# A change to a kernel

A Trainium2 kernel in raw Bass. Each change is traced through the code before it is run; then its result is given, and at the end why.

## The inputs

From the reference program:

~~~python
D_MODEL = 1024
BATCH = 1
SEQ = 512
DEPTH = 2
DEC_BATCH = 1
DEC_SEQ = 512
PAST_LEN = 128
GRID_W = 64
EPS = 1e-6
MLA_HEADS = 8
QK_NOPE = 64
QK_ROPE = 32
V_DIM = 64
Q_LORA = 256
KV_LORA = 256
ROPE_THETA = 10000.0
ATTN_BLOCK = 128
MLA_WIDTH = MLA_HEADS * V_DIM
NA_HEADS = 8
NA_DIM = 64
NA_WIN_H = 8
NA_WIN_W = 16
NA_WIDTH = NA_HEADS * NA_DIM
MIX0_WIDTH = MLA_WIDTH + NA_WIDTH
IN0_SIZES = (Q_LORA, KV_LORA, QK_ROPE, NA_WIDTH, NA_WIDTH, NA_WIDTH, MIX0_WIDTH)
IN0_WIDTH = sum(IN0_SIZES)
ML_HEADS = 4
ML_INNER = 2 * D_MODEL
ML_DIM = ML_INNER // ML_HEADS
ML_CONV = 5
QKV_BLOCK = 4
QKV_NB = ML_INNER // QKV_BLOCK
ML_CHUNK = 128
N_EVEN = (DEPTH + 1) // 2
N_ODD = DEPTH // 2
kernel_name = 'hybrid_mla_natten_mlstm_encoder'
~~~

The reference program's inputs, by name, type and shape:

~~~text
x_prompt: float32 [1, 512, 1024]
x_sample: float32 [1, 512, 1024]
c_prompt: float32 [1, 1024]
c_sample: float32 [1, 1024]
g_norm: float32 [2, 1024]
w_ada: float32 [2, 1024, 3072]
b_ada: float32 [2, 3072]
g_final: float32 [1024]
w_in0: float32 [1, 1024, 3104]
g_qlat: float32 [1, 256]
g_kvlat: float32 [1, 256]
w_uq: float32 [1, 256, 768]
w_ukv: float32 [1, 256, 1024]
na_rpb: float32 [1, 8, 15, 31]
w_out0: float32 [1, 1024, 1024]
w_in1: float32 [1, 1024, 4096]
conv_w: float32 [1, 5, 2048]
conv_b: float32 [1, 2048]
w_q: float32 [1, 512, 4, 4]
w_k: float32 [1, 512, 4, 4]
w_v: float32 [1, 512, 4, 4]
w_gate: float32 [1, 6144, 16]
b_gate: float32 [1, 16]
g_mh: float32 [1, 2048]
skip: float32 [1, 2048]
w_out1: float32 [1, 2048, 1024]
~~~

## The kernel

This version passes the check below. Parts that the changes do not touch are left out, as marked.

~~~python
import concourse.bass as bass
from concourse import mybir
F32 = mybir.dt.float32
F32R = mybir.dt.float32r
ALU = mybir.AluOpType
ACT = mybir.ActivationFunctionType
AX = mybir.AxisListType
P = 128
D = 1024
T = 512
G = 2
DC = D // P
TM = T // P
EPS = 1e-6
LAT = 256
HEADS = 8
NOPE, ROPE, VD = 64, 32, 64
QK = NOPE + ROPE
NA_D = 64
GRID_W = 64
ROWS = T // GRID_W
WIN_W = 16
INNER = 2048
IC = INNER // P
ML_H = 4
HC = IC // ML_H
ML_D = INNER // ML_H
TAPS = 5
NEG = -1e30
RPB_R, RPB_C = 15, 31
PADW = 128
BANDS = 14
VA = dict(c=(0, 16), gn=(16, 32), bada=(32, 80), gfin=(80, 88), gq=(88, 90), gkv=(90, 92), convb=(92, 108))
VB = dict(convw=(0, 80), gmh=(80, 96), skip=(96, 112))
CONST = {}
_at = 0
for _n, _w in (("ident", P), ("perm", P), ("ones", P), ("cos", T), ("sin", T), ("dmf", P), ("dmb", P),
               ("sel", 8 * P), ("band", GRID_W), ("blk", 32), ("mf", 1), ("mb", 1), ("eps", 1), ("one", 1), ("mhalf", 1)):
    CONST[_n] = (_at, _at + _w)
    _at += _w
CONST_W = _at
B_LAT, B_NAQK, B_NAV, B_KR = 0, 4, 12, 16
B_GATE, B_OUT0 = 17, 25
B_XM, B_Z, B_OUT1 = 33, 49, 65
B_END = 81
SLOTS = 3
PAIRS = 2
def trunk(nc, xs, vec_srcs, w_ada, w_in0, w_uq, w_ukv, rpb, w_out0, w_in1, w_q, w_k, w_v, w_gate, b_gate,
          w_out1, const_in, out):
    a_rows = nc.dram_tensor("a_rows", (2 * ML_H, T), F32, kind="Internal").ap()
    rpb_pad = nc.dram_tensor("rpb_pad", (HEADS * RPB_R, PADW), F32, kind="Internal").ap()
    sems = {}
    def sem(name):
        if name not in sems:
            sems[name] = nc.alloc_semaphore(name)
        return sems[name]
    free = [0]
    nc.alloc_sbuf_tensor("arena", [P, 53200], F32)
    arena_at = nc.sbuf_base - 4 * 53200
    def take(n, at=None):
        lo = free[0] if at is None else at
        if at is None:
            free[0] += (n + 7) // 8 * 8
        assert lo + n <= 53200, (lo, n)
        return nc.alloc_sbuf_tensor_at(f"at_{lo}_{n}", [P, n], F32, offset=arena_at + 4 * lo)[:, :]
    def chunks(ap, w):
        return ap.rearrange("p (c w) -> p c w", w=w)
    def take_r(name, n, at=None):
        lo = free[0] if at is None else at
        if at is None:
            free[0] += n
        assert lo + n <= 53200, (name, lo, n)
        return nc.alloc_sbuf_tensor_at(name, [P, n], F32R, offset=arena_at + 4 * lo)[:, :]
    const = take(CONST_W)
    def cst(name, rows=P):
        a, b = CONST[name]
        return const[0:rows, a:b]
    ident = cst("ident")
    vecA, vecB = take(P), take(P)
    mod = take(2 * 24 * G).rearrange("p (l c g) -> p l c g", l=2, g=G)
    scl = take(2 * DC * G).rearrange("p (l c g) -> p l c g", l=2, g=G)
    rsx = take(TM * G).rearrange("p (m g) -> p m g", g=G)
    rsg = take(TM)
    modg = take(2 * 24).rearrange("p (l c) -> p l c", l=2)
    sclg = take(2 * DC).rearrange("p (l c) -> p l c", l=2)
    bif = take(2)
    Gt = chunks(take(IC * P), P)
    BDv = chunks(take(IC * P), P)
    Weff = chunks(take(2 * IC * 40), 40)
    xT = chunks(take(DC * T), T)
    htmp_lo = free[0]
    htmp = chunks(take(2 * T), T)
    rstd = take(T)
    yrs = take(TM)
    warm = take(1)
    whi = take_r("w_hi", PAIRS * DC * P).rearrange("p (s k n) -> p s k n", s=PAIRS, k=DC)
    wlo = take_r("w_lo", PAIRS * DC * P).rearrange("p (s k n) -> p s k n", s=PAIRS, k=DC)
    ring_lo = free[0]
    wring = take(SLOTS * DC * P).rearrange("p (s k n) -> p s k n", s=SLOTS, k=DC)
    acc_lo = free[0]
    acc = take(T)
    LAYER = free[0]
    def at_layer():
        free[0] = LAYER
    at_layer()
    rowsA, rowsB = take(P), take(P)
    siluc = take(DC * G)
    padt = take(PADW)
    rpbt = take(32)
    Araw = take(3 * 64).rearrange("p (w c i) -> p w c i", w=3, i=4)
    X = take(3 * IC * P).rearrange("p (w c m) -> p w c m", w=3, m=P)
    wg = chunks(take(3 * IC * 16), 16)
    ada_w = chunks(take(4 * 3 * D), 3 * D)
    modrow = take(3 * D)
    x1 = chunks(take(D), D)
    xsq = htmp.rearrange("p c w -> p (c w)")
    ssx = take(TM * G).rearrange("p (m g) -> p m g", g=G)
    PROLOGUE_END = free[0]
    at_layer()
    uq = chunks(take(2 * 768), 768)
    ukv = chunks(take(2 * 1024), 1024)
    lat = chunks(take(4 * T), T)
    kr = take(T)
    Pt = chunks(take(3 * T, at=LAYER), T)
    PT = chunks(take(2 * T, at=LAYER + 3 * T), T)
    T2 = chunks(take(2 * 896, at=LAYER + 5 * T), 896)
    sb = chunks(take(2 * T, at=LAYER + 5 * T + 2 * 896), T)
    sq = chunks(take(2 * T), T)
    lnv = take(T)
    n_lo = free[0]
    naq = chunks(take(4 * T), T)
    nak = chunks(take(4 * T), T)
    nav = chunks(take(4 * T), T)
    k_lo = free[0]
    kcat = chunks(take(8 * T), T)
    vmla = chunks(take(4 * T), T)
    nmx = take(64)
    rsum = take(64)
    rinv = take(64)
    q_lo = free[0]
    qcat = chunks(take(8 * T), T)
    otok = chunks(take(4 * D), D)
    sg0 = chunks(take(2 * T, at=LAYER), T)
    otmp = chunks(take(2 * T, at=LAYER + 2 * T), T)
    o_lo = q_lo + 8 * T
    xin = chunks(take(4 * D, at=53200 - 4 * D), D)
    assert PROLOGUE_END <= 53200 - 4 * D
    t0 = chunks(take(3 * T, at=o_lo), T)
    t1 = chunks(take(3 * T, at=o_lo + 3 * T), T)
    lsq = chunks(take(4 * T, at=q_lo), T)
    dg = take(T, at=q_lo)
    navT = chunks(take(2 * T, at=n_lo + 3 * 4 * T + 8 * T), T)
    lnl = chunks(take(2 * T, at=q_lo + 4 * T), T)
    lrs = chunks(take(2 * T, at=q_lo + 6 * T), T)
    qpe = chunks(take(2 * T, at=o_lo + 6 * T), T)
    def pair(name, hi_at, lo_at, n=DC):
        return (chunks(take_r(name + "_hi", n * T, at=hi_at), T), chunks(take_r(name + "_lo", n * T, at=lo_at), T))
    h_A = pair("h_a", k_lo, o_lo)
    h_D = pair("h_d", n_lo, n_lo + DC * T)
    o_D = pair("o_d", n_lo + 2 * DC * T, q_lo)
    assert n_lo + 3 * DC * T <= q_lo
    at_layer()
    xm = chunks(take(IC * T), T)
    xc = chunks(take(IC * T), T)
    L1 = free[0]
    h_E = pair("h_e", L1, L1 + DC * T)
    free[0] = L1 + 2 * DC * T
    yconv = chunks(take(2 * T, at=free[0]), T)
    sq1 = chunks(take(2 * T), T)
    sg1 = chunks(take(2 * T), T)
    lnv1 = take(T)
    utmp = htmp
    u_H = pair("u_h", LAYER, LAYER + IC * T, n=IC)
    Vs = pair("v_g", L1, L1 + 4 * T, n=4)
    kks = pair("kk_g", L1 + 8 * T, L1 + 12 * T, n=4)
    pts = pair("pt_g", L1 + 8 * T, L1 + 12 * T, n=4)
    Pn = chunks(take(4 * T, at=L1 + 16 * T), T)
    gA = take(T, at=L1 + 20 * T)[0:8, :]
    xcs = pair("xc_g", L1 + 21 * T, L1 + 25 * T, n=4)
    assert L1 + 29 * T <= 53200
    Dm = chunks(take(4 * T, at=ring_lo), T)
    Am = chunks(take(2 * T, at=ring_lo + 4 * T), T)
    Abc = chunks(take(2 * T, at=htmp_lo), T)
    g_rows = [take(T, at=L1 + (16 + n) * T) for n in range(4)] + [take(T, at=ring_lo + n * T) for n in range(2)]
    free[0] = acc_lo
    cols = take(64).rearrange("p (m k r) -> p m k r", m=4, k=2)
    den = chunks(take(8), 2)
    bnst = take(4 * 6)
    mv = take(8).rearrange("p (m k) -> p m k", k=2)
    hrs = take(8)
    hln = take(8)
    yst = chunks(take(4 * D, at=LAYER), D)
    PS = [nc.alloc_psum_tensor(f"ps{n}", [P, T], F32) for n in range(8)]
    def ps(n):
        return PS[n][:, :]
    def va(name, n=0):
        return vecA[:, VA[name][0] + n:VA[name][0] + n + 1]
    def vb(name, n=0):
        return vecB[:, VB[name][0] + n:VB[name][0] + n + 1]
    def w_src(b):
        def cut(w, lo, n=P):
            return w[:, lo:lo + n].rearrange("(k p) n -> p k n", p=P)
        if b < B_NAQK:
            return cut(w_in0, b * P)
        if b < B_KR:
            return cut(w_in0, 544 + (b - B_NAQK) * P)
        if b == B_KR:
            return cut(w_in0, 512)
        if b < B_OUT0:
            return cut(w_in0, 2080 + (b - B_GATE) * P)
        if b < B_XM:
            return cut(w_out0, (b - B_OUT0) * P)
        if b < B_Z:
            return cut(w_in1, (b - B_XM) * P)
        if b < B_OUT1:
            return cut(w_in1, INNER + (b - B_Z) * P)
        j, half = divmod(b - B_OUT1, 2)
        return cut(w_out1[half * D:(half + 1) * D, :], j * P)
    streamed = [SLOTS]
    def first_weights(sp):
        for b in range(SLOTS):
# ... lines 222 to 248 left out
    ADA = 2 * DC
    with nc.Block() as block:
        @block.sync
        def _(sp):
            sp.dma_start(const, const_in[:, :]).then_inc(sem("p_const"), 16)
            for k, (tile, row, src) in enumerate(vec_srcs):
                t = rowsA if tile == 0 else rowsB
                n = src.shape[0]
                sp.wait_ge(sem("p_zero"), 2)
                sp.dma_start(t[row:row + n, :], src).then_inc(sem("p_rows"), 16)
            for m in range(TM):
                sp.dma_start(xin[:, m], xs[0, m * P:(m + 1) * P, :]).then_inc(sem("x_in"), 16)
            for b in range(ADA):
                l, k = divmod(b, DC)
                if b >= 4:
                    sp.wait_ge(sem("p_ada_used"), b - 3)
                sp.dma_start(ada_w[:, b % 4], w_ada[l, k * P:(k + 1) * P, :]).then_inc(sem(f"p_w{b % 4}"), 16)
            first_weights(sp)
# ... lines 267 to 345 left out
        def _(act):
            act.wait_ge(sem("p_vec"), 1)
            act.activation(siluc.rearrange("p (k g) -> p g k", g=G),
                           vecA[:, 0:16].rearrange("p (g k) -> p g k", g=G), ACT.Silu).then_inc(sem("p_silu"), 1)
            act.wait_ge(sem("x_in"), 16 * TM)
            for n in range(G * TM):
                g_, m = divmod(n, TM)
                if n:
                    act.wait_ge(sem("p_ssx"), n)
                if g_:
                    act.wait_ge(sem("p_x1"), 16 * (m + 1))
                act.activation(xsq, x1[:, 0] if g_ else xin[:, m], ACT.Square, accum_out=ssx[:, m, g_:g_ + 1])\
                    .then_inc(sem("p_ssx"), 1)
            for b in range(PAIRS):
                act_split_first(act, b)
# ... lines 361 to 437 left out
    def dve_h(dve, n, l, h):
        for c in range(DC + 1):
            if c < DC:
                if n == 0:
                    dve.wait_ge(sem("xT_copied"), c + 1)
                if c >= 2:
                    dve.wait_ge(sem("h_lo"), DC * n + c - 1)
                dve.scalar_tensor_tensor(htmp[:, c % 2], xT[:, c], sclg[:, l, c:c + 1], rstd, ALU.mult, ALU.mult)\
                    .then_inc(sem("h_scaled"), 1)
            if c >= 1:
# ... lines 448 to 453 left out
    def act_h(act, n, l, h, which=range(DC)):
# ... lines 455 to 479 left out
    with nc.Fori(0, G) as g:
        with nc.Block() as block:
            @block.sync
            def _(sp):
                stream_weights(sp, 3)
                for k in range(2):
                    for dst, w, a, e in ((uq[:, k, 0:512], w_uq, 0, NOPE), (uq[:, k, 512:768], w_uq, NOPE, QK),
                                         (ukv[:, k, 0:512], w_ukv, 0, NOPE), (ukv[:, k, 512:1024], w_ukv, NOPE, NOPE + VD)):
                        src = w[k * P:(k + 1) * P, :].rearrange("p (h d) -> p h d", h=HEADS)[:, :, a:e]
                        sp.dma_start(dst.rearrange("p (h d) -> p h d", h=HEADS), src).then_inc(sem("up_in"), 16)
                stream_weights(sp, B_GATE)
# ... lines 491 to 547 left out
            def dve_copy(o, i, s):
                return nc.vector.tensor_scalar(o, i, s, None, ALU.mult)
# ... lines 550 to 583 left out
            def act_x(act, c):
                act.wait_ge(sem("xT_full"), c + 1)
                act.activation(xT[:, c], ps(c % 4), ACT.Copy).then_inc(sem("xT_copied"), 1)
            @block.scalar
            def _(act):
                for c in range(3):
                    act_x(act, c)
                for c in range(DC):
                    if c + 3 < DC:
                        act_x(act, c + 3)
                    act_h(act, 0, 0, h_A, (c,))
                for b in range(B_GATE):
                    if b % 2:
                        act_split(act, b + PAIRS)
                        continue
                    if b == B_NAQK + 2:
                        for c in range(4):
                            act.wait_ge(sem("a_ev_dve" if c % 2 else "a_ev_act"), c // 2 + 1)
                            act.activation(lsq[:, c], lat[:, c], ACT.Square).then_inc(sem("lat_sq"), 1)
                    if b == B_NAV:
                        for n in range(2):
                            act.wait_ge(sem("lat_ms"), n + 1)
                            act.activation(lnl[:, n], ps(5 + n), ACT.Ln, bias=cst("eps"), scale=1.0 / LAT)\
                                .then_inc(sem("lat_ln"), 1)
                        for n in range(2):
                            act.wait_ge(sem("lat_ln"), n + 1)
                            act.activation(lrs[:, n], lnl[:, n], ACT.Exp, scale=-0.5).then_inc(sem("lat_rstd"), 1)
                    act.wait_ge(sem("blk_done"), b + 1)
                    if b >= B_NAV + 2:
                        evacuate_nav(act, act_copy, b - 2)
                    evacuate(act_copy, b).then_inc(sem("a_ev_act"), 1)
                    act_split(act, b + PAIRS)
        QS = QK ** -0.5
        J_KR, J_QPE, J_QN, J_QR, J_KN, J_V, J_END = 0, 1, 3, 7, 9, 13, 17
# ... lines 618 to 621 left out
            def _(act):
                for n in range(2):
                    act.wait_ge(sem("b_full"), J_QPE + n + 1)
                    act.activation(qpe[:, n], b_bank(J_QPE + n), ACT.Copy, scale=QS).then_inc(sem("b_act"), 1)
                for p in range(4):
                    act.wait_ge(sem("b_full"), J_QN + p + 1)
                    for e in range(2):
                        act.activation(qcat[0:64, 2 * p + e], b_bank(J_QN + p)[64 * e:64 * e + 64], ACT.Copy, scale=QS)\
                            .then_inc(sem("b_act"), 1)
                act.wait_ge(sem("b_kpe"), 1)
                for h in range(1, HEADS):
                    act.activation(kcat[64:96, h], kcat[64:96, 0], ACT.Copy).then_inc(sem("b_kpes"), 1)
            @block.vector
            def _(dve):
                dve.wait_ge(sem("b_full"), J_KR + 1)
                dve.tensor_tensor(t1[0:32, 2], b_bank(J_KR)[0:32], cst("sin", 32), ALU.mult).then_inc(sem("b_t1"), 1)
                dve.wait_ge(sem("b_t1"), 1)
                dve.wait_ge(sem("b_t0"), 1)
                dve.tensor_tensor(kcat[64:96, 0], t0[0:32, 2], t1[0:32, 2], ALU.add).then_inc(sem("b_kpe"), 1)
                for k in range(2):
                    dve.wait_ge(sem("b_full"), J_QR + k + 1)
                    dve.tensor_tensor(t1[:, k], b_bank(J_QR + k), cst("sin"), ALU.mult).then_inc(sem("b_t1"), 1)
                for h in range(HEADS):
                    k, lo = h // 4, 32 * (h % 4)
                    dve.wait_ge(sem("b_t1"), 2 + k)
                    dve.wait_ge(sem("b_t0"), 2 + k)
                    dve.tensor_tensor(qcat[64:96, h], t0[lo:lo + 32, k], t1[lo:lo + 32, k], ALU.add)\
                        .then_inc(sem("b_qr"), 1)
                for p in range(4):
                    dve.wait_ge(sem("b_full"), J_KN + p + 1)
                    for e in range(2):
                        dve.tensor_copy(kcat[0:64, 2 * p + e], b_bank(J_KN + p)[64 * e:64 * e + 64])\
                            .then_inc(sem("b_kn"), 1)
                for m in range(TM):
                    dve.wait_ge(sem("b_full"), J_V + m + 1)
                    dve.tensor_copy(vmla[:, m], b_bank(J_V + m)).then_inc(sem("b_v"), 1)
            @block.gpsimd
            def _(pool):
                pool.tensor_tensor(t0[0:32, 2], kr[0:32, :], cst("cos", 32), ALU.mult).then_inc(sem("b_t0"), 1)
                for k in range(2):
                    pool.wait_ge(sem("b_act"), k + 1)
                    pool.tensor_tensor(t0[:, k], qpe[:, k], cst("cos"), ALU.mult).then_inc(sem("b_t0"), 1)
            @block.sync
            def _(sp):
                sp.sem_clear(sem("x_in"))
                for name in ("w_first", "w_hi_first", "w_lo_first"):
                    sp.sem_clear(sem(name))
                stream_weights(sp, B_GATE)
# ... lines 670 to 702 left out
        UN = 2 * HEADS * TM
        with nc.Block() as block:
            SB = (0, 1, 6, 7)
            LT, LV = 2, 4
            @block.sync
            def _(sp):
                for h in range(HEADS):
                    if h >= 2:
                        sp.wait_ge(sem("c_bias"), TM * (h - 1))
                    for rr in range(2):
                        src = bass.AP(tensor=rpb_pad.tensor, offset=h * RPB_R * PADW + (1 - rr) * PADW,
                                      ap=[[1, GRID_W], [PADW, BANDS], [1, GRID_W]])
                        sp.dma_start(T2[64 * rr:64 * rr + 64, h % 2].rearrange("p (e k) -> p e k", k=GRID_W), src)\
                            .then_inc(sem(f"t2_in{h % 2}"), 16)
                stream_weights(sp, B_GATE)
            @block.gpsimd
            def _(pool):
                band = cst("band").unsqueeze(1).to_broadcast([P, BANDS, GRID_W])
                for h in range(HEADS):
                    pool.wait_ge(sem(f"t2_in{h % 2}"), 32 * (h // 2 + 1))
                    t = T2[:, h % 2].rearrange("p (e k) -> p e k", k=GRID_W)
                    pool.tensor_tensor(t, t, band, ALU.add).then_inc(sem("t2_ready"), 1)
# ... lines 725 to 790 left out
            def _(act):
                for i in range(UN + LT):
                    if i < UN:
                        act.wait_ge(sem("c_max"), i + 1)
                        if i >= 3:
                            act.wait_ge(sem("c_t"), i - 2)
                        src = ps(SB[i % 4]) if i < UN // 2 else sb[:, i % 2]
                        act.activation(Pt[:, i % 3], src, ACT.Exp, bias=nmx[:, i:i + 1],
                                       accum_out=rsum[:, i:i + 1]).then_inc(sem("c_exp"), 1)
                    if i >= LT:
                        j = i - LT
                        act.wait_ge(sem("c_t"), j + 1)
                        if j >= 2:
                            act.wait_ge(sem("c_pv"), j - 1)
                        act.activation(PT[:, j % 2], ps(2 + j % 2), ACT.Copy).then_inc(sem("c_ptc"), 1)
        def residual(n, b0, kblocks, src, l, sqb, src_ready):
            def on_pe(pe):
# ... lines 808 to 825 left out
                for m in range(TM):
                    for k, part in enumerate((acc, sqb[:, (DC - 1) % 2])):
                        last = pe.matmul(ps(0)[:, m:m + 1], part[:, m * P:(m + 1) * P], cst("ones")[:, 0:1],
                                         start=(k == 0), stop=(k == 1))
                last.then_inc(sem("ms_full"), 1)
            def on_dve(dve):
                for j in range(DC):
                    for q in range(kblocks):
                        dve_split(dve, b0 + kblocks * j + q + PAIRS)
                    dve.wait_ge(sem("blk_done"), b0 + kblocks * (j + 1))
                    dve.scalar_tensor_tensor(xT[:, j], ps(4 + j % 4), modg[:, l, 16 + j:17 + j], xT[:, j],
                                             ALU.mult, ALU.add).then_inc(sem("x_upd"), 1)
            def on_act(act):
                for j in range(DC):
# ... lines 840 to 842 left out
                    if j >= 2:
                        act.wait_ge(sem("sq_added"), (DC - 1) * (n - 1) + j - 1)
                    act.activation(sqb[:, j % 2], xT[:, j], ACT.Square).then_inc(sem("sq_done"), 1)
                    if l == 1:
                        act.wait_ge(sem("sq_done"), DC * l + j + 1)
                        act.activation(xT[:, j], xT[:, j], ACT.Copy, scale=va("gfin", j)).then_inc(sem("x_gfin"), 1)
            return on_pe, on_dve, on_act
        with nc.Block() as block:
            d_pe, d_dve, d_act = residual(1, B_OUT0, 1, o_D, 0, sq, "d_o")
            @block.sync
            def _(sp):
                stream_weights(sp, B_XM)
            @block.gpsimd
            def _(pool):
                pool_squares(pool, 1, sq)
            @block.tensor
            def _(pe):
                for c in range(DC):
                    if c >= 2:
                        pe.wait_ge(sem("d_tmp"), c - 1)
                    for m in range(TM):
                        pe.transpose(ps(c % 2)[:, m * P:(m + 1) * P], otok[:, m, c * P:(c + 1) * P], ident)
                    if c == 1:
                        pe_project_two(pe, B_GATE, (ps(2), ps(3)), h_D, 1)
                    if c >= 2:
                        pe_project(pe, B_GATE + c, ps(2 + c % 2), h_D)
                d_pe(pe)
            @block.scalar
            def _(act):
                act_h(act, 1, 0, h_D)
                for c in range(DC):
                    act.wait_ge(sem("blk_done"), B_GATE + c + 1)
                    act.activation(sg0[:, c % 2], ps(2 + c % 2), ACT.Silu).then_inc(sem("d_sg"), 1)
                    act_split(act, B_GATE + c + PAIRS)
                    act.wait_ge(sem("d_tmp"), c + 1)
                    act.activation(o_D[0][:, c], otmp[:, c % 2], ACT.Copy).then_inc(sem("d_hi"), 1)
                d_act(act)
            @block.vector
            def _(dve):
                dve_h(dve, 1, 0, h_D)
                for c in range(DC):
                    dve.wait_ge(sem("d_sg"), c + 1)
                    if c >= 2:
                        dve.wait_ge(sem("d_o"), c - 1)
                    dve.tensor_tensor(otmp[:, c % 2], ps(c % 2), sg0[:, c % 2], ALU.mult).then_inc(sem("d_tmp"), 1)
                    dve_split(dve, B_GATE + c + PAIRS)
                    dve.wait_ge(sem("d_hi"), c + 1)
                    dve.tensor_tensor(o_D[1][:, c], otmp[:, c % 2], o_D[0][:, c].bitcast(F32), ALU.subtract)\
                        .then_inc(sem("d_o"), 1)
                d_dve(dve)
        E_BANK, GATE_BANK = 4, 7
# ... lines 894 to 932 left out
        def pe_gates(pe, c):
            pe.wait_ge(sem("e_xc"), c + 1)
            for a, src in ((0, xc), (1, xm)):
                last = pe.matmul(ps(GATE_BANK)[0:40], Weff[:, 2 * c + a], src[:, c],
                                 start=(c == 0 and a == 0), stop=(c == IC - 1 and a == 1))
            if c == IC - 1:
                last.then_inc(sem("f_pre"), 1)
        def act_gates(act):
            act.wait_ge(sem("f_abs"), 1)
            act.activation(gE, gE, ACT.Exp, scale=-1.0).then_inc(sem("f_act"), 1)
            act.wait_ge(sem("f_act"), 1)
            act.activation(gE, gE, ACT.Ln, bias=cst("one", 8)).then_inc(sem("f_act"), 1)
        def act_floor(act):
            act.wait_ge(sem("f_bm"), 1)
            act.activation(gE, gE, ACT.Exp, scale=-1.0).then_inc(sem("f_fl"), 1)
        def dve_gates(dve, meanwhile, then):
            n = [0]
            def link(ins):
                n[0] += 1
                ins.then_inc(sem("f_dve"), 1)
                dve.wait_ge(sem("f_dve"), n[0])
            def blend(o, fwd, bwd):
                link(dve.tensor_scalar(o, fwd, cst("mf", 8), None, ALU.mult))
                link(dve.scalar_tensor_tensor(o, bwd, cst("mb", 8), o, ALU.mult, ALU.add))
            dve.memset(gOnes, 1.0)
            dve.wait_ge(sem("f_pre"), 1)
            link(dve.tensor_scalar(gF, ps(GATE_BANK)[32:40], bif[0:8, 1:2], None, ALU.add))
            dve.scalar_tensor_tensor(gE, gF, -1.0, gF, ALU.mult, ALU.max).then_inc(sem("f_abs"), 1)
            dve.tensor_scalar(gI, ps(GATE_BANK)[0:8], bif[0:8, 0:1], None, ALU.add).then_inc(sem("f_gI"), 1)
            meanwhile()
            dve.wait_ge(sem("f_gI"), 1)
            dve.wait_ge(sem("f_act"), 2)
            link(dve.scalar_tensor_tensor(gF, gF, 0.0, gE, ALU.min, ALU.subtract))
            dve.tensor_tensor_scan(gB, gOnes, gF, 0.0, ALU.mult, ALU.add)
            link(dve.tensor_tensor_scan(gR[:, ::-1], gOnes, gF[:, ::-1], 0.0, ALU.mult, ALU.add))
            blend(gB, gB, gR)
            link(dve.tensor_tensor(gA, gI, gB, ALU.subtract))
            dve.sem_inc(sem("f_a"), 1)
            dve.tensor_tensor_scan(gI, gOnes, gA, 0.0, ALU.mult, ALU.max)
            link(dve.tensor_tensor_scan(gR[:, ::-1], gOnes, gA[:, ::-1], 0.0, ALU.mult, ALU.max))
            blend(gI, gI, gR)
            dve.tensor_tensor(gE, gB, gI, ALU.add).then_inc(sem("f_bm"), 1)
            then()
            dve.wait_ge(sem("f_cols"), 1)
            src = ps(4)[:, 0:64].rearrange("p (m k r) -> p m k r", m=4, k=2)
            dve.tensor_scalar(cols[:, :, 0], src[:, :, 0], -1.0, None, ALU.mult).then_inc(sem("f_colc"), 1)
            dve.tensor_copy(cols[:, :, 1], src[:, :, 1]).then_inc(sem("f_colc"), 1)
        def reach(d, i):
            return (0, (i + 1) * P) if d == 0 else (i * P, T)
        with nc.Block() as block:
            @block.sync
            def _(sp):
                stream_weights(sp, B_Z - SLOTS)
                sp.wait_ge(sem("f_a"), 1)
                sp.dma_start(a_rows, gA).then_inc(sem("g_ar"), 16)
                sp.wait_ge(sem("g_ar"), 16)
                for h in range(ML_H):
                    if h == 0:
                        sp.wait_ge(sem("e_xc"), IC)
                    else:
                        sp.wait_ge(sem("g_D"), 14 * h)
                        sp.wait_ge(sem("g_Am"), 2 * h)
                    for d in range(2):
                        r = 4 * d + h
                        sp.dma_start(Abc[:, d], a_rows[r:r + 1, :].to_broadcast([P, T])).then_inc(sem("g_ab"), 16)
            @block.gpsimd
            def _(pool):
                def split_x(h, c):
                    n = h * HC + c
                    pool.wait_ge(sem("e_xc"), n + 1)
                    if h == 0 and c == 0:
                        pool.wait_ge(sem("h_hi"), 3 * DC)
                    if h > 0:
                        pool.wait_ge(sem("g_s"), 4 * h)
                    pool.tensor_copy(xcs[0][:, c], xc[:, n]).then_inc(sem("g_xh"), 1)
                    pool.wait_ge(sem("g_xh"), n + 1)
                    pool.tensor_tensor(xcs[1][:, c], xc[:, n], xcs[0][:, c].bitcast(F32), ALU.subtract)\
                        .then_inc(sem("g_xs"), 1)
                def masked(h):
                    pool.wait_ge(sem("g_ab"), 32 * (h + 1))
                    if h > 0:
                        pool.wait_ge(sem("g_D"), 14 * h)
                    else:
                        pool.wait_ge(sem("w_lo"), B_Z)
                    for d in range(2):
                        mask = cst("dmf" if d else "dmb").unsqueeze(1).to_broadcast([P, TM, P])
                        pool.tensor_tensor(chunks(Am[:, d], P), chunks(Abc[:, d], P), mask, ALU.subtract)\
                            .then_inc(sem("g_Am"), 1)
                def norm_factors(h, m):
                    n = 4 * h + m
                    pool.wait_ge(sem("g_mv"), n + 1)
                    pool.tensor_scalar(hln[:, m:m + 1], mv[:, m, 1:2], cst("eps"), None, ALU.add).then_inc(sem("g_ln"), 1)
                    pool.wait_ge(sem("g_ln"), n + 1)
                    pool.tensor_tensor(hrs[:, m:m + 1], hln[:, m:m + 1], cst("mhalf"), ALU.pow).then_inc(sem("g_rp"), 1)
                    pool.wait_ge(sem("g_rp"), n + 1)
                    pool.tensor_scalar(hrs[:, 4 + m:5 + m], mv[:, m, 0:1], hrs[:, m:m + 1], -1.0, ALU.mult, ALU.mult)\
                        .then_inc(sem("g_rs"), 1)
                for c in range(HC):
                    split_x(0, c)
                masked(0)
                for c in range(HC):
                    split_x(1, c)
                masked(1)
                for h in range(ML_H):
                    for c in range(HC):
                        if h + 2 < ML_H:
                            split_x(h + 2, c)
                        norm_factors(h, c)
                    for c in range(HC):
                        n = h * HC + c
                        pool.wait_ge(sem("g_kf"), n + 1)
                        pool.tensor_scalar(xc[:, n], xc[:, n], vb("skip", n), 1.0, ALU.mult, ALU.mult)\
                            .then_inc(sem("g_skx"), 1)
                    if h + 2 < ML_H:
                        masked(h + 2)
            @block.tensor
            def _(pe):
                def keys(h):
                    for c in range(HC):
                        n = h * HC + c
                        if h == 1:
                            pe.wait_ge(sem("f_gI"), 1)
                        elif h > 1:
                            pe.wait_ge(sem("g_hn"), 4 * (h - 2) + c + 1)
                        pe.wait_ge(sem("e_xc"), n + 1)
                        pe.matmul(ps(c + (4 if h else 0)), Gt[:, n], xc[:, n], start=True, stop=True)\
                            .then_inc(sem("g_kf"), 1)
                def token_values(h):
                    for n in range(TM):
                        if h == 0:
                            pe.wait_ge(sem("g_kk"), n + 1)
                        elif h + 1 < ML_H:
                            pe.wait_ge(sem("g_kk"), 4 * (h + 1) + n + 1)
                        else:
                            pe.wait_ge(sem("g_hn"), 4 * (h - 1) + n + 1)
                        o = ps(n + (4 if h else 0))
                        for c in range(HC):
                            last = pe.matmul(o[:, c * P:(c + 1) * P], xm[:, h * HC + c, n * P:(n + 1) * P],
                                             BDv[:, h * HC + c], start=True, stop=True)
                        last.then_inc(sem("g_vf"), 1)
                def scores(h):
                    pe.wait_ge(sem("g_kk"), 4 * h + 4)
                    pe.wait_ge(sem("g_xs"), 4 * h + 4)
                    for i in range(TM):
                        if h == 0:
                            pe.wait_ge(sem("g_v"), i + 1)
                        else:
                            pe.wait_ge(sem("g_P"), 8 * (h - 1) + 2 * (i + 1))
                        for c in range(HC):
                            last = three(pe, ps(i), (xcs[0][:, c, i * P:(i + 1) * P], xcs[1][:, c, i * P:(i + 1) * P]),
                                         (kks[0][:, c], kks[1][:, c]), c == 0, c == HC - 1)
                        last.then_inc(sem("g_s"), 1)
                def gate_columns():
                    pe.wait_ge(sem("f_fl"), 1)
                    pe.wait_ge(sem("g_kk"), 4 + 1)
                    for m in range(TM):
                        pe.transpose(ps(4)[:, 16 * m:16 * m + 8], gI[:, m * P:(m + 1) * P], ident[0:8, 0:8])
                        last = pe.transpose(ps(4)[:, 16 * m + 8:16 * m + 16], gE[:, m * P:(m + 1) * P], ident[0:8, 0:8])
                    last.then_inc(sem("f_cols"), 1)
                def turn(h):
                    pe.wait_ge(sem("g_Pn"), 4 * h + 4)
                    for s in range(TM):
                        if h == 0:
                            pe.wait_ge(sem("g_kk"), 4 + s + 1)
                            pe.wait_ge(sem("f_colc"), 2)
                        else:
                            pe.wait_ge(sem("g_u"), 4 * (h - 1) + s + 1)
                        for i in range(TM):
                            last = pe.transpose(ps(4 + s)[:, i * P:(i + 1) * P], Pn[:, i, s * P:(s + 1) * P], ident)
                        last.then_inc(sem("g_t"), 1)
                def values(h):
                    pe.wait_ge(sem("g_v"), 4 * h + 4)
                    pe.wait_ge(sem("g_pt"), 4 * h + 4)
                    for m in range(TM):
                        for s in range(TM):
                            last = three(pe, ps(4 + m), (pts[0][:, s, m * P:(m + 1) * P], pts[1][:, s, m * P:(m + 1) * P]),
                                         (Vs[0][:, s], Vs[1][:, s]), s == 0, s == TM - 1)
                        last.then_inc(sem("g_num"), 1)
                def back(h):
                    pe.wait_ge(sem("g_hn"), 4 * h + 4)
                    for c in range(HC):
                        if h + 1 < ML_H:
                            pe.wait_ge(sem("g_v"), 4 * (h + 1) + c + 1)
                        for m in range(TM):
                            last = pe.transpose(ps(4 + c)[:, m * P:(m + 1) * P],
                                                xm[:, h * HC + m, c * P:(c + 1) * P], ident)
                        last.then_inc(sem("g_tr"), 1)
                pe_up(pe)
                keys(0)
                token_values(0)
                pe_gates(pe, IC - 2)
                pe_gates(pe, IC - 1)
                scores(0)
                keys(1)
                gate_columns()
                for h in range(ML_H):
                    if h + 1 < ML_H:
                        scores(h + 1)
                    turn(h)
                    values(h)
                    if h + 2 < ML_H:
                        keys(h + 2)
                    if h + 1 < ML_H:
                        token_values(h + 1)
                    back(h)
            @block.scalar
            def _(act):
                def hi_keys(h):
                    for c in range(HC):
                        act.wait_ge(sem("g_kf"), 4 * h + c + 1)
                        if h == 0 and c == 0:
                            act.wait_ge(sem("blk_done"), B_Z)
                        if h == 1 and c == 0:
                            act.wait_ge(sem("g_s"), 4)
                        act.activation(kks[0][:, c], ps(c + (4 if h else 0)), ACT.Copy).then_inc(sem("g_kh"), 1)
                def hi_values(h):
                    for n in range(TM):
                        act.wait_ge(sem("g_vf"), 4 * h + n + 1)
                        act.activation(Vs[0][:, n], ps(n + (4 if h else 0)), ACT.Copy).then_inc(sem("g_vh"), 1)
                def decay(h, i):
                    if i == 0:
                        act.wait_ge(sem("g_Am"), 2 * h + 2)
                    if h == 0 and i == 0:
                        act.wait_ge(sem("f_colc"), 2)
                    if 4 * h + i >= 2:
                        act.wait_ge(sem("g_Pn"), 4 * h + i - 1)
                    for d in range(2):
                        a = cols[:, i, 0, 4 * d + h:4 * d + h + 1]
                        sl = Dm[:, 2 * (i % 2) + d]
                        act.activation(sl[:, i * P:(i + 1) * P], Am[:, d, i * P:(i + 1) * P], ACT.Exp, bias=a)\
                            .then_inc(sem("g_D"), 1)
                        lo, hi = (0, i * P) if d == 0 else ((i + 1) * P, T)
                        if hi > lo:
                            act.activation(sl[:, lo:hi], Abc[:, d, lo:hi], ACT.Exp, bias=a).then_inc(sem("g_D"), 1)
                def normalise(h, m):
                    act.wait_ge(sem("g_rs"), 4 * h + m + 1)
                    act.activation(xm[:, h * HC + m], ps(4 + m), ACT.Identity, bias=hrs[:, 4 + m:5 + m],
                                   scale=hrs[:, m:m + 1]).then_inc(sem("g_hn"), 1)
                act_up(act)
                hi_keys(0)
                act_gates(act)
                hi_values(0)
                act_floor(act)
                hi_keys(1)
                for i in range(TM):
                    decay(0, i)
                for h in range(ML_H):
                    for s in range(TM):
                        act.wait_ge(sem("g_t"), 4 * h + s + 1)
                        act.activation(pts[0][:, s], ps(4 + s), ACT.Copy).then_inc(sem("g_ph"), 1)
                    for i in range(TM):
                        if h + 1 < ML_H:
                            decay(h + 1, i)
                        normalise(h, i)
                    if h + 2 < ML_H:
                        hi_keys(h + 2)
                    if h + 1 < ML_H:
                        hi_values(h + 1)
            @block.vector
            def _(dve):
                dves = [0]
                def link(ins):
                    dves[0] += 1
                    ins.then_inc(sem("g_dve"), 1)
                    dve.wait_ge(sem("g_dve"), dves[0])
                def lo_keys(h):
                    for c in range(HC):
                        dve.wait_ge(sem("g_kh"), 4 * h + c + 1)
                        dve.tensor_tensor(kks[1][:, c], ps(c + (4 if h else 0)), kks[0][:, c].bitcast(F32), ALU.subtract)\
                            .then_inc(sem("g_kk"), 1)
                def lo_values(h):
                    for n in range(TM):
                        dve.wait_ge(sem("g_vh"), 4 * h + n + 1)
                        dve.tensor_tensor(Vs[1][:, n], ps(n + (4 if h else 0)), Vs[0][:, n].bitcast(F32), ALU.subtract)\
                            .then_inc(sem("g_v"), 1)
                def weights(h, i):
                    n = 4 * h + i
                    dve.wait_ge(sem("g_s"), n + 1)
                    dve.wait_ge(sem("g_D"), 14 * h + (3, 7, 11, 14)[i])
                    sl = [Dm[:, 2 * (i % 2) + d] for d in range(2)]
                    for d in range(2):
                        lo, hi = reach(d, i)
                        dve.scalar_tensor_tensor(sl[d][:, lo:hi], ps(i)[:, lo:hi], ML_D ** -0.5, sl[d][:, lo:hi],
                                                 ALU.mult, ALU.mult, accum_out=den[:, i, d:d + 1]).then_inc(sem("g_P"), 1)
                    dve.wait_ge(sem("g_P"), 2 * n + 2)
                    floor = cols[:, i, 1].rearrange("p (d r) -> p d r", d=2)[:, :, h]
                    r = den[:, i]
                    t = hln[:, 4:6]
                    link(dve.scalar_tensor_tensor(t, r, -1.0, floor, ALU.mult, ALU.max))
                    link(dve.tensor_tensor(r, r, t, ALU.max))
                    link(dve.reciprocal(r, r))
                    if h > 0 and i == 0:
                        dve.wait_ge(sem("g_t"), 4 * h)
                    lo, hi = i * P, (i + 1) * P
                    ins = dve.tensor_scalar(Pn[:, i, 0:hi], sl[0][:, 0:hi], r[:, 0:1], None, ALU.mult)
                    if hi < T:
                        dve.tensor_scalar(Pn[:, i, hi:T], sl[1][:, hi:T], r[:, 1:2], None, ALU.mult)
                    link(ins)
                    dve.scalar_tensor_tensor(Pn[:, i, lo:hi], sl[1][:, lo:hi], r[:, 1:2], Pn[:, i, lo:hi],
                                             ALU.mult, ALU.add).then_inc(sem("g_Pn"), 1)
                def stats(h, m):
                    dve.wait_ge(sem("g_num"), 4 * h + m + 1)
                    link(dve.bn_stats(bnst[:, 6 * m:6 * m + 6], ps(4 + m)))
                    if h > 0:
                        dve.wait_ge(sem("g_rs"), 4 * (h - 1) + m + 1)
                    dve.bn_aggr(mv[:, m], bnst[:, 6 * m:6 * m + 6]).then_inc(sem("g_mv"), 1)
                dve_up(dve)
                lo_keys(0)
                dve_gates(dve, lambda: lo_values(0), lambda: lo_keys(1))
                for i in range(TM):
                    weights(0, i)
                for h in range(ML_H):
                    for s in range(TM):
                        dve.wait_ge(sem("g_ph"), 4 * h + s + 1)
                        dve.tensor_tensor(pts[1][:, s], ps(4 + s), pts[0][:, s].bitcast(F32), ALU.subtract)\
                            .then_inc(sem("g_pt"), 1)
                    for i in range(TM):
                        if h + 1 < ML_H:
                            weights(h + 1, i)
                        stats(h, i)
                    if h + 2 < ML_H:
                        lo_keys(h + 2)
                    if h + 1 < ML_H:
                        lo_values(h + 1)
                    for c in range(HC):
                        n = h * HC + c
                        dve.wait_ge(sem("g_tr"), n + 1)
                        dve.wait_ge(sem("g_skx"), n + 1)
                        dve.scalar_tensor_tensor(xc[:, n], ps(4 + c), vb("gmh", n), xc[:, n], ALU.mult, ALU.add)\
                            .then_inc(sem("g_u"), 1)
        with nc.Block() as block:
            h_pe, h_dve, h_act = residual(2, B_OUT1, 2, u_H, 1, sq1, "h_u")
            @block.sync
            def _(sp):
                stream_weights(sp, B_END)
                sp.wait_ge(sem("blk_done"), B_OUT1)
                for m in range(TM):
                    sp.dma_start(xin[:, m], xs[G - 1, m * P:(m + 1) * P, :]).then_inc(sem("x_in"), 16)
                sp.wait_ge(sem("w_lo"), B_END - PAIRS)
                first_weights(sp)
                done_with(sp, ("a_", "b_", "c_", "d_", "e_", "f_", "g_", "lat_", "nav_", "xT_", "rs_", "dg_", "t2_", "up_"))
            @block.gpsimd
            def _(pool):
                pool_squares(pool, 2, sq1)
            @block.tensor
            def _(pe):
                for c in range(IC):
                    if c >= 3:
                        pe.wait_ge(sem("h_sg"), c - 2)
                    if c == 0:
                        pe_project_two(pe, B_Z, (ps(1), ps(2)), h_E, 3)
                    if c >= 2:
                        pe_project(pe, B_Z + c, ps(1 + c % 3), h_E)
                h_pe(pe)
            @block.scalar
            def _(act):
                act_h(act, 3, 1, h_E)
                for c in range(IC):
                    act.wait_ge(sem("blk_done"), B_Z + c + 1)
                    act.activation(sg1[:, c % 2], ps(1 + c % 3), ACT.Silu).then_inc(sem("h_sg"), 1)
                    act_split(act, B_Z + c + PAIRS)
                    act.wait_ge(sem("h_tmp"), c + 1)
                    act.activation(u_H[0][:, c], utmp[:, c % 2], ACT.Copy).then_inc(sem("h_uhi"), 1)
                h_act(act)
            @block.vector
            def _(dve):
                dve_h(dve, 3, 1, h_E)
                for c in range(IC):
                    dve.wait_ge(sem("h_sg"), c + 1)
                    if c >= 2:
                        dve.wait_ge(sem("h_u"), c - 1)
                    dve.tensor_tensor(utmp[:, c % 2], xc[:, c], sg1[:, c % 2], ALU.mult).then_inc(sem("h_tmp"), 1)
                    dve_split(dve, B_Z + c + PAIRS)
                    dve.wait_ge(sem("h_uhi"), c + 1)
                    dve.tensor_tensor(u_H[1][:, c], utmp[:, c % 2], u_H[0][:, c].bitcast(F32), ALU.subtract)\
                        .then_inc(sem("h_u"), 1)
                h_dve(dve)
        with nc.Block() as block:
            def bank(n):
                return ps(1 + n % 7)
            @block.scalar
            def _(act):
                act.activation(warm, cst("one"), ACT.Ln).then_inc(sem("warm"), 1)
                act.wait_ge(sem("ms_full"), 2)
                act.activation(lnv1[:, 0:TM], ps(0)[:, 0:TM], ACT.Ln, bias=cst("eps"), scale=1.0 / D)\
                    .then_inc(sem("i_ln"), 1)
                act.wait_ge(sem("i_ln"), 1)
                act.activation(yrs, lnv1[:, 0:TM], ACT.Exp, scale=-0.5).then_inc(sem("i_rs"), 1)
                act.wait_ge(sem("i_rs"), 1)
                for m in range(TM):
                    act.wait_ge(sem("i_full"), 2 * m + 1)
                    act.activation(yst[:, m, 0:T], bank(2 * m), ACT.Copy, scale=yrs[:, m:m + 1])\
                        .then_inc(sem("i_ev_act"), 1)
                    if m < PAIRS:
                        act_split_first(act, m)
            @block.vector
            def _(dve):
                dve.wait_ge(sem("i_rs"), 1)
                for m in range(TM):
                    dve.wait_ge(sem("i_full"), 2 * m + 2)
                    dve.tensor_scalar(yst[:, m, T:D], bank(2 * m + 1), yrs[:, m:m + 1], None, ALU.mult)\
                        .then_inc(sem("i_ev_dve"), 1)
                    if m < PAIRS:
                        dve_split_first(dve, m)
            @block.tensor
            def _(pe):
                for n in range(2 * TM):
                    if n >= 7:
                        pe.wait_ge(sem("i_ev_act"), 1)
                    m, half = divmod(n, 2)
                    for c in range(4):
                        last = pe.transpose(bank(n)[:, c * P:(c + 1) * P], xT[:, 4 * half + c, m * P:(m + 1) * P], ident)
                    last.then_inc(sem("i_full"), 1)
            @block.sync
            def _(sp):
                done_with(sp, ("w_in", "w_hi", "w_lo", "blk_", "h_", "x_", "sq_", "modg", "ln_", "rstd_"))
                for m in range(TM):
                    sp.wait_ge(sem("i_ev_act"), m + 1)
                    sp.wait_ge(sem("i_ev_dve"), m + 1)
                    sp.dma_start(out[bass.ds(g, 1), m * P:(m + 1) * P, :].rearrange("a p d -> p (a d)"), yst[:, m])\
                        .then_inc(sem("y_out"), 16)
                sp.wait_ge(sem("y_out"), 16 * TM)
                sp.wait_ge(sem("x_in"), 16 * TM)
                sp.wait_ge(sem("w_first"), 16 * SLOTS)
        done_with(nc.sync, ("",))
        nc.all_engine_barrier()
def constants():
# ... lines 1360 to 1374 left out
    put("cos", np.tile(np.cos(ang).T, (8, 1)))
    put("sin", np.tile(np.sin(ang).T, (8, 1)))
# ... lines 1377 to 1393 left out
def kernel(**inputs):
# ... lines 1395 to 1411 left out
    t = {k: nc.dram_tensor(k, v.shape, F32, kind="ExternalInput").ap() for k, v in arrays.items()}
    out = nc.dram_tensor("out", (G, T, D), F32, kind="ExternalOutput").ap()
# ... lines 1414 to 1423 left out
~~~

## The check

Each version is built for the chip and then run in the instruction-level simulator with its race detector on. The run must end, and the outputs must be finite and agree with the reference within bounds. A version can fail by a data race, a semaphore race, a deadlock, NaN or inf, wrong values, a read of memory that it has not written, or a refusal by the build. The simulator fills memory that was never written with NaN and refuses most reads of bytes that still belong to an earlier tile.

## Change 1, to the kernel above

~~~diff
--- before.py
+++ after.py
@@ -1035,15 +1035,15 @@
                 masked(1)
                 for h in range(ML_H):
                     for c in range(HC):
-                        if h + 2 < ML_H:
-                            split_x(h + 2, c)
-                        norm_factors(h, c)
-                    for c in range(HC):
                         n = h * HC + c
                         pool.wait_ge(sem("g_kf"), n + 1)
                         pool.tensor_scalar(xc[:, n], xc[:, n], vb("skip", n), 1.0, ALU.mult, ALU.mult)\
                             .then_inc(sem("g_skx"), 1)
+                    for c in range(HC):
+                        norm_factors(h, c)
                     if h + 2 < ML_H:
+                        for c in range(HC):
+                            split_x(h + 2, c)
                         masked(h + 2)
             @block.tensor
             def _(pe):
@@ -1070,10 +1070,10 @@
                             last = pe.matmul(o[:, c * P:(c + 1) * P], xm[:, h * HC + c, n * P:(n + 1) * P],
                                              BDv[:, h * HC + c], start=True, stop=True)
                         last.then_inc(sem("g_vf"), 1)
-                def scores(h):
+                def scores(h, part):
                     pe.wait_ge(sem("g_kk"), 4 * h + 4)
                     pe.wait_ge(sem("g_xs"), 4 * h + 4)
-                    for i in range(TM):
+                    for i in part:
                         if h == 0:
                             pe.wait_ge(sem("g_v"), i + 1)
                         else:
@@ -1122,14 +1122,18 @@
                 token_values(0)
                 pe_gates(pe, IC - 2)
                 pe_gates(pe, IC - 1)
-                scores(0)
+                scores(0, range(TM))
                 keys(1)
                 gate_columns()
                 for h in range(ML_H):
                     if h + 1 < ML_H:
-                        scores(h + 1)
+                        scores(h + 1, (0, 1))
                     turn(h)
+                    if h + 1 < ML_H:
+                        scores(h + 1, (2,))
                     values(h)
+                    if h + 1 < ML_H:
+                        scores(h + 1, (3,))
                     if h + 2 < ML_H:
                         keys(h + 2)
                     if h + 1 < ML_H:
@@ -1177,12 +1181,18 @@
                 for i in range(TM):
                     decay(0, i)
                 for h in range(ML_H):
+                    if h + 1 < ML_H:
+                        decay(h + 1, 0)
+                        decay(h + 1, 1)
                     for s in range(TM):
                         act.wait_ge(sem("g_t"), 4 * h + s + 1)
                         act.activation(pts[0][:, s], ps(4 + s), ACT.Copy).then_inc(sem("g_ph"), 1)
-                    for i in range(TM):
-                        if h + 1 < ML_H:
-                            decay(h + 1, i)
+                    if h + 1 < ML_H:
+                        decay(h + 1, 2)
+                    normalise(h, 0)
+                    if h + 1 < ML_H:
+                        decay(h + 1, 3)
+                    for i in range(1, TM):
                         normalise(h, i)
                     if h + 2 < ML_H:
                         hi_keys(h + 2)
@@ -1246,10 +1256,17 @@
                         dve.wait_ge(sem("g_ph"), 4 * h + s + 1)
                         dve.tensor_tensor(pts[1][:, s], ps(4 + s), pts[0][:, s].bitcast(F32), ALU.subtract)\
                             .then_inc(sem("g_pt"), 1)
-                    for i in range(TM):
-                        if h + 1 < ML_H:
-                            weights(h + 1, i)
-                        stats(h, i)
+                    if h + 1 < ML_H:
+                        weights(h + 1, 0)
+                        weights(h + 1, 1)
+                    stats(h, 0)
+                    stats(h, 1)
+                    if h + 1 < ML_H:
+                        weights(h + 1, 2)
+                    stats(h, 2)
+                    stats(h, 3)
+                    if h + 1 < ML_H:
+                        weights(h + 1, 3)
                     if h + 2 < ML_H:
                         lo_keys(h + 2)
                     if h + 1 < ML_H:
~~~

### Trace

1. Hunks in diff order.
   - Pool loop: the `skip` multiplies on `xc` (waiting on `g_kf`, raising `g_skx`) move first. `norm_factors` (`hln`, `hrs`, `g_mv`, `g_ln`, `g_rp`, `g_rs`) follows, then `split_x(h + 2, c)` (`xcs`, `g_s`, `g_xh`, `g_xs`), then `masked`.
   - `scores(h, part)`: takes a subset of rows i; banks `ps(i)`, operands `xcs` and `kks`, semaphore `g_s`.
   - PE loop: rows 0,1 of `scores(h + 1)` before `turn(h)`, row 2 between `turn(h)` and `values(h)`, row 3 after `values(h)`.
   - ACT loop: `decay(h + 1, 0)` and `(…, 1)` before the `pts[0]` copies, row 2 after them, row 3 after `normalise(h, 0)`; touches `Dm`, `g_D`, `g_Pn`.
   - DVE loop: order becomes weights 0,1, stats 0,1, weights 2, stats 2,3, weights 3; touches `Dm`, `ps(i)`, `Pn`, `g_P`, `g_Pn`, `g_mv`.

2. Pool, the early `skip`. Could it overwrite `xc[:, n]` before a reader is done? For h=0 it waits `g_kf` >= 1..4, raised by the `keys(0)` matmuls. The other printed readers are `split_x(0, c)`, earlier on Pool and covered by Pool's own waits on `g_xh` in `split_x(1, c)` before the loop, and `pe_gates`. The calls for IC-2 and IC-1 are printed after `token_values(0)` and touch xc[14] and xc[15]. Those chunks are scaled at h=3 after `g_kf` >= 15 and 16, from `keys(3)`, which PE issues later than the gates. The gate calls for low c are in `pe_up`, which is left out but called before `keys(0)`. The Trainium skill's TensorE page states that matmuls start and complete in program order, so `g_kf` covers them. The DVE addition into `xc[:, n]` still waits on `g_skx`. This closes.

3. Pool, late `split_x`. For h=0, `split_x(2, 0)` waits `g_s` >= 8, which is the last row of `scores(1)`. Rows are still raised in order 0,1,2,3, so 8 means all of head 1 has been read from `xcs`. At h=1 the wait is 12, and at h=2 there is no split. `scores(2)` waits `g_xs` >= 12, which `split_x(2, 3)` raises. This closes for `xcs`.

4. Semaphore progress, loop trip h=0. Is there a cycle?
   - PE: `scores(1, (0, 1))` waits `g_kk` 8, `g_xs` 8, and `g_P` 2 and 4, all supplied before the loop by `lo_keys(1)`, `split_x(1)` and `weights(0, i)`. `turn(0)` waits `g_Pn` 4 and `g_colc`-type counts (`f_colc` 2), supplied. Row 2 waits `g_P` 6. `values(0)` waits `g_v` 4 and `g_pt` 4. Row 3 waits `g_P` 8, supplied by `weights(0, 3)`.
   - ACT: `decay(1, 0)` waits `g_Am` 4 and `g_Pn` 3; `decay(1, 1)` waits `g_Pn` 4. `masked(1)` needs `g_D` 14, complete after `decay(0, 3)` (3+4+4+3 = 14), and `g_ab` 64. After the `g_t` copies, `decay(1, 2)` waits `g_Pn` 5 from `weights(1, 0)`, which needs `g_s` 5 and `g_D` 17, both already issued.
   - `normalise(0, 0)` waits `g_rs` 1, needing `stats(0, 0)`, which needs `g_num` 1. DVE reaches it after `weights(1, 1)` (`g_s` 6, `g_D` 21). `decay(1, 3)` waits `g_Pn` 6, supplied.
   - DVE: `weights(1, 2)` needs `g_s` 7 and `g_D` 25; `weights(1, 3)` needs `g_s` 8 and `g_D` 28. Both come without needing anything later on DVE.
   - Pool: `norm_factors(0, 0..3)` follow `g_mv` 1..4; then `g_s` 8, `g_ab` 96, `g_D` 28. All are reachable.
   No cycle.

5. Middle and last trips. At h=1, `decay(2, 0)` waits `g_Am` 6 from `masked(2)`, which was freed by `g_s` 8 and `g_D` 28. `scores(2, (0, 1))` waits `g_kk` 12, from `keys(2)` after `g_hn` 1..4. `turn(1)` waits `g_Pn` 8 and `g_u` 1..4, from DVE after `back(0)`. At h=3 there are no `scores` or `decay` calls, and only turn, values and back remain. No deadlock.

6. `Dm` reuse: slot pairs alternate by i%2, and `decay` for sequence index n waits `g_Pn` >= n-1, the completion of weights n-2. The guard is untouched. `Pn`: `weights(1, 0)` waits `g_t` 4, so `turn(0)` has read all of `Pn`. Closed by `if h > 0 and i == 0: dve.wait_ge(sem("g_t"), 4 * h)`.

7. PSUM banks: scores row i writes `ps(i)` after `g_P` 8(h-1)+2(i+1), while turn and values use `ps(4..7)`. Banks 2 and 3 are not touched by turn or values. The new interleaving causes no bank conflict.

8. The SBUF operands of the delayed scores. Is `kks` still intact when rows 2 and 3 run? The declarations are:
   `kks = pair("kk_g", L1 + 8 * T, L1 + 12 * T, n=4)` and
   `pts = pair("pt_g", L1 + 8 * T, L1 + 12 * T, n=4)`.
   They are the same bytes: `pts[0][:, s]` is `kks[0][:, s]`, and likewise for the low halves.

9. Before the change, all four rows of `scores(h + 1)` preceded `turn(h)` on PE. ACT's wait on `g_t` therefore implied, by matmul order, that every read of `kks` for head h+1 was over. That was the only ordering between those reads and the `pts` writes.

10. After the change, trip h=0. PE finishes the transposes for s=0 and raises `g_t` to 1. ACT passes `act.wait_ge(sem("g_t"), 4 * h + s + 1)` and runs `act.activation(pts[0][:, s], ps(4 + s), ACT.Copy)`, writing `kks[0][:, 0]`. PE meanwhile goes through s=1..3 and then runs row 2. That row's `three(pe, ps(i), ..., (kks[0][:, c], kks[1][:, c]), ...)` reads `kks` for c=0..3. The body of `three` is left out, but its operands are printed at the call. Row 2 waits only `g_kk` 8, `g_xs` 8 and `g_P` 6, all met earlier.

11. Does any wait order those two? None of row 2's waits is raised after the ACT copies. ACT's waits cover `turn(0)` only, not row 2, which follows it. DVE's writes of `pts[1][:, s]` depend on `g_ph`, and this too gives no edge to row 2. Both directions are unordered.

12. Row 3 comes after `values(0)`, which waits `g_pt` 4. By then all of `kks` surely holds the transposed weights of head 0, so row 3 of head 1 multiplies by the wrong operand. This happens later than the unordered access in step 10. It repeats for h=1 and h=2.

13. Forecast: progress is sound and the bank guards hold. The first fault is the unordered pair of `pts[0][:, s]` writes by ACT against `kks[0]` reads by PE in `scores(1, (2,))`. It is present on every schedule, since no edge exists. The wrong operand of row 3 ranks second. The race detector should report a data race.

Verdict before the run: it fails with a data race (chance of passing: 2 in 100).

### Result

The version failed with a data race.

~~~text
RaceCondition: Single-core race (core 0)
WRITE(pt_g_hi_134) without proper synchronization with prior op READ(kk_g_hi_132) which is PE instruction #2251, but this WRITE is only synchronized with PE instructions through #2236.
Prior Instruction I-5282 :  PE Matmult out=[dt.float32@ps2_set:[[512, 128], [1, 512]]] in=[dt.float32r@kk_g_hi_132_set:[[2048, 128], [1, 512]], dt.float32r@xc_g_lo_139_set+256:[[2048, 128], [1, 128]]] start_tensor_calc=False stop_tensor_calc=False tile_size=(128, 128) tile_position=(0, 0) 
Current Instruction I-6046 : ACT Activation wait:S[g_t]>=1 out=[dt.float32r@pt_g_hi_134_set:[[2048, 128], [1, 512]]] in=[dt.float32@ps4_set:[[512, 128], [1, 512]], 0, 1, 0] func=ActivationFunctionType.Copy  update:S[g_ph]++1
~~~

## Trying a fix

Steps 8 to 11 found it: the message's ps2 read of kk_g_hi is row 2 of `scores(1)`, and its write is the first `pts[0]` copy behind g_t>=1. All rows must finish before the copies; L1 + 29T already equals 53200, so row 3 must also precede `values(h)`.

~~~diff
--- before.py
+++ after.py
@@ -1131,8 +1131,6 @@
                     turn(h)
                     if h + 1 < ML_H:
-                        scores(h + 1, (2,))
+                        scores(h + 1, (2, 3))
                     values(h)
-                    if h + 1 < ML_H:
-                        scores(h + 1, (3,))
                     if h + 2 < ML_H:
                         keys(h + 2)
@@ -1185,4 +1183,6 @@
                         decay(h + 1, 0)
                         decay(h + 1, 1)
+                    if h + 1 < ML_H:
+                        act.wait_ge(sem("g_s"), 4 * h + 8)
                     for s in range(TM):
                         act.wait_ge(sem("g_t"), 4 * h + s + 1)
~~~

Count 4h + 8 of `g_s` ends the last row of head h + 1, so ACT's copies, and DVE's through `g_ph`, follow every read of `kks`. The risk is a deadlock. Beyond the `g_kk` and `g_xs` counts that rows 0 and 1 have already awaited, rows 2 and 3 need only `g_P` up to 8h + 8, raised before the `g_Pn` that `turn(h)` awaits, and nothing from ACT's copies. The last head has no scores and skips the wait. The moved Pool work could still hide a fault, though its counts close. Chance of passing: 88 in 100.

The patched version passed the check.

The pass confirms the cause and shows no deadlock or hidden fault on the simulator; the patched version was not run on a chip. It cures the overlap in time: `kks` is fully read before ACT overwrites it. It gives up row 3 behind `values(h)` and the overlap of the copies with row 2; in the change, row 3 never overlapped them, because it followed the `g_pt` wait. "must also precede" holds only while `pts` shares those bytes; a full arena does not rule out bytes idle in this block.

## Why change 1 failed

The deciding rule is that a wait on a semaphore raised by one PE instruction orders nothing against the PE instructions issued after that one. Before the change, the order on PE alone protected the shared bytes, because ACT's wait on `g_t` covered the scores as well.

A chip would be harmed too (not run). Row 3 follows `values(h)`, which waits for `g_pt`, so by the code it always multiplies overwritten keys; row 2 depends on timing.

The trace in hindsight. Steps 8 to 11 decided it: the shared bytes, then the missing edge between the ACT copy and row 2. The recounted waits hold: `g_D` 17, 21, 25, 28; `g_Pn` 3 to 6; `g_s` 8 and 12.

Step 12's second fault, row 3 reading transposed weights, follows from `g_pt` 4 but was not run alone. The patched version lacks it, because row 3 now precedes `values(h)` and the copies wait for `g_s`. That version keeps the new order on Pool and DVE, and on ACT apart from the added wait, so its pass supports the no-deadlock and bank findings of steps 4 to 7 in the simulator. It does not test row 3 in the place that the change gave it. Step 2 leaned on the left-out `pe_up` for the early gate calls, and step 10 on the left-out body of `three`.

To carry over. When work is moved past the instruction whose semaphore releases another engine, list every write to the bytes that the moved work reads, and every access to the bytes that it writes, under any buffer name, and check that each is still ordered against the moved work on the intended side.
